# A change to a kernel

A Trainium2 kernel in raw Bass for eight cores. Each change is traced through the code before it is run; then its result is given, and at the end why.

## The inputs

From the reference program:

~~~python
D_MODEL = 1024
BATCH = 8
SEQ = 4096
DEPTH = 1
DEC_BATCH = 128
DEC_SEQ = 8
PAST_LEN = 16384
PAGE_SIZE = 128
MIX_WIDTH = D_MODEL
HG_WIDTH = MIX_WIDTH // 2
HG_EXPAND = 128
HG_HEADS = HG_WIDTH // HG_EXPAND
HG_DK = HG_EXPAND
HG_DV = HG_WIDTH // HG_HEADS
HG_CHUNK = 32
SWA_WIDTH = MIX_WIDTH - HG_WIDTH
SWA_HEAD_DIM = 64
SWA_Q_HEADS = SWA_WIDTH // SWA_HEAD_DIM
SWA_KV_HEADS = 2
SWA_GROUP = SWA_Q_HEADS // SWA_KV_HEADS
WINDOW = 128
SWA_SCALE = SWA_HEAD_DIM ** -0.5
D_FF = 4 * D_MODEL
EPS = 1e-6
IN_SPLITS = (HG_WIDTH, HG_WIDTH, HG_WIDTH, HG_WIDTH,
             SWA_Q_HEADS * SWA_HEAD_DIM, SWA_KV_HEADS * SWA_HEAD_DIM, SWA_KV_HEADS * SWA_HEAD_DIM)
N_IN = sum(IN_SPLITS)
kernel_name = 'hymba_hgrn2_swa_sink_decoder_step'
def setup_inputs(seed: int = 0) -> dict:
    key = jax.random.key(seed)
    ks = jax.random.split(key, 16)
    WB = min(WINDOW, PAST_LEN)
    nrm = jax.random.normal
    f32 = jnp.float32
    return {
        'x_prompt': nrm(ks[0], (BATCH, SEQ, D_MODEL), f32),
        'x_sample': nrm(ks[1], (DEC_BATCH, DEC_SEQ, D_MODEL), f32),
        'state_hgrn': 0.5 * nrm(ks[2], (DEPTH, DEC_BATCH, HG_HEADS, HG_DK, HG_DV), f32),
        'cache_swa_k': nrm(ks[3], (DEPTH, DEC_BATCH, WB, SWA_KV_HEADS, SWA_HEAD_DIM), f32),
        'cache_swa_v': nrm(ks[4], (DEPTH, DEC_BATCH, WB, SWA_KV_HEADS, SWA_HEAD_DIM), f32),
        'ln_mix': 1.0 + 0.02 * nrm(ks[5], (DEPTH, D_MODEL), f32),
        'w_in': nrm(ks[6], (DEPTH, D_MODEL, N_IN), f32) * D_MODEL ** -0.5,
        'lb_logits': 0.1 * nrm(ks[7], (DEPTH + 1, HG_HEADS * HG_DK), f32),
        'hg_norm': 1.0 + 0.02 * nrm(ks[8], (DEPTH, HG_DV), f32),
        'sinks': nrm(ks[9], (DEPTH, SWA_Q_HEADS), f32),
        'w_out': nrm(ks[10], (DEPTH, MIX_WIDTH, D_MODEL), f32) * MIX_WIDTH ** -0.5,
        'ln_mlp': 1.0 + 0.02 * nrm(ks[11], (DEPTH, D_MODEL), f32),
        'w_up': nrm(ks[12], (DEPTH, D_MODEL, D_FF), f32) * D_MODEL ** -0.5,
        'w_down': nrm(ks[13], (DEPTH, D_FF, D_MODEL), f32) * D_FF ** -0.5,
        'ln_final': 1.0 + 0.02 * nrm(ks[14], (D_MODEL,), f32),
    }
~~~

## The kernel

This version passes the check below. Parts that the changes do not touch are left out, as marked.

~~~python
import os
import numpy as np
import concourse.bass as bass
import concourse.mybir as mybir
from concourse.bass_utils import run_bass_kernel_spmd
F32 = mybir.dt.float32
BF16 = mybir.dt.bfloat16
AF = mybir.ActivationFunctionType
ALU = mybir.AluOpType
NCORES = 8
D = 1024
NT = 32
G = 4
NG = NT // G
NSLOT = 5
NCH = 24
EPS = 1e-6
W_DENSE = 0.25
W_ATT = 1.6
W_OUT = 0.6
W_WAIT = 3.0
W_SEQ = 1.2
PACE = 1.04
LEAD = 5
RIDE = 3
class Buf:
    __slots__ = ("ap", "w", "r", "al")
    def __init__(self, ap):
        self.ap = ap
        self.w = None
        self.r = {}
        self.al = ()
    def __getitem__(self, k):
        return self.ap[k]
class Eng:
    def __init__(self, h, semname):
        self.h = h
        self.semname = semname
        self.n = 0
        self.waited = {}
class Prog:
    def __init__(self, nc):
        self.nc = nc
        self.sems = {}
        self.dcnt = {}
        self.E = {}
        for name, h in (("pe", nc.tensor), ("act", nc.scalar), ("dve", nc.vector),
                        ("pool", nc.gpsimd), ("sp", nc.sync)):
            self.sems["e_" + name] = nc.alloc_semaphore("e_" + name)
            self.E[name] = Eng(h, "e_" + name)
    def dsem(self, name):
        if name not in self.sems:
            self.sems[name] = self.nc.alloc_semaphore(name)
            self.dcnt[name] = 0
        return name
    def _wait(self, e, tok):
        if tok is None:
            return
        sn, v = tok
        if e is self.E["pe"] and sn == "e_pe":
            return
        if e.waited.get(sn, 0) >= v:
            return
        e.h.wait_ge(self.sems[sn], v)
        e.waited[sn] = v
    def _deps(self, e, reads, writes):
        for b in reads:
            self._wait(e, b.w)
        for b in writes:
            self._wait(e, b.w)
            for sn, v in b.r.items():
                self._wait(e, (sn, v))
            for o in b.al:
                self._wait(e, o.w)
                for sn, v in o.r.items():
                    self._wait(e, (sn, v))
    @staticmethod
    def _mark(tok, reads, writes):
        sn, v = tok
        for b in reads:
            if b.r.get(sn, 0) < v:
                b.r[sn] = v
        for b in writes:
            b.w = tok
            b.r = {}
    def op(self, en, fns, reads=(), writes=()):
# ... lines 87 to 94 left out
        e.n += 1
        tok = (e.semname, e.n)
        self._mark(tok, reads, writes)
        return tok
    def dma(self, out, in_, reads=(), writes=(), sem=None, q="sp"):
        e = self.E[q]
        sem = sem + "_" + q
        self.dsem(sem)
        self._deps(e, reads, writes)
        ins = e.h.dma_start(out=out, in_=in_)
        ins.then_inc(self.sems[sem], 16)
        self.dcnt[sem] += 16
        tok = (sem, self.dcnt[sem])
        self._mark(tok, reads, writes)
        return tok
    def wait_engines(self, waiters, targets):
        for wn in waiters:
            e = self.E[wn]
            for tn in targets:
                t = self.E[tn]
                if t.n > 0:
                    self._wait(e, (t.semname, t.n))
class Carver:
    def __init__(self, pool_ap, nbytes, off=0):
        self.pool = pool_ap
        self.nbytes = nbytes
        self.off = off
        self.spans = []
    def take(self, free_shape, dt, parts=None):
# ... lines 124 to 126 left out
        assert self.off + nb <= self.nbytes, ("carve overflow", self.off, nb, self.nbytes)
        ap = self.pool[:, s:s + nb // 2]
        if dt == F32:
            ap = ap.bitcast(F32)
        if len(free_shape) > 1:
            names = "abcd"[:len(free_shape)]
            ap = ap.rearrange("p (%s) -> p %s" % (" ".join(names), " ".join(names)),
                              **{k: int(v) for k, v in zip(names, free_shape)})
        bufs = [Buf(ap)] if parts is None else [Buf(a) for a in parts(ap)]
        for b in bufs:
            self.spans.append((self.off, self.off + nb, b))
        self.off += (nb + 31) // 32 * 32
        return bufs[0] if parts is None else (bufs, ap)
def share(one, two):
    for a0, a1, a in one.spans:
        for b0, b1, b in two.spans:
            if a0 < b1 and b0 < a1:
                a.al = a.al + (b,)
                b.al = b.al + (a,)
class NS:
    pass
def build_program(worder=None, weights=None):
    record = worder is None
    wsum = {}
    WORDER = [] if record else list(worder)
    nc = bass.Bass("TRN2", target_bir_lowering=False, dynamic_dma_scratch_size=4096)
    P = Prog(nc)
    def din(name, shape, dt=F32):
        return nc.dram_tensor(name, list(shape), dt, kind="ExternalInput").ap()
    def dout(name, shape, dt=F32):
        return nc.dram_tensor(name, list(shape), dt, kind="ExternalOutput").ap()
    x_d = din("x", [NT * 128, D])
    xs_d = din("xs", [128, D])
    st_d = din("st", [16, 4, 128, 128])
    ck_d = din("ck", [16, 128, 128])
    cv_d = din("cv", [16, 128, 128])
    wall_d = din("wall", [NCH, 128, 4096])
# ... lines 164 to 178 left out
    wbf_d = nc.dram_tensor("wbf", [NCH, 128, 4096], BF16).ap()
    final_toks = []
    def wait_final():
        mx = {}
        for sn_, v_ in final_toks:
            mx[sn_] = max(mx.get(sn_, 0), v_)
        for sn_, v_ in mx.items():
            P._wait(P.E["sp"], (sn_, v_))
    def sb(name, free_shape, dt):
        return Buf(nc.alloc_sbuf_tensor("s_" + name, [128] + list(free_shape), dt)[:])
    C = NS()
# ... lines 190 to 213 left out
    NXS = 8
    XR = nc.alloc_sbuf_tensor("XR", [128, NXS * 2048], BF16)
# ... lines 216 to 219 left out
    NST = 8
    stat = [(sb("ssq%d" % i, [1], F32), sb("tv%d" % i, [1], F32), sb("rs%d" % i, [1], F32)) for i in range(NST)]
    class Cols:
        __slots__ = ("ap", "t")
        def __init__(self, ap, cut):
            self.ap = ap
            n = int(ap.shape[2])
            if cut == "cols":
                self.t = [Buf(ap[:, :, j * 128:(j + 1) * 128]) for j in range(n // 128)]
            else:
                self.t = [Buf(ap[:, k, :]) for k in range(8)]
        def __getitem__(self, k):
            return self.ap[k]
    xnT = Cols(sb("xnT", [8, 512], BF16).ap, "cols")
    hnTs = [Cols(sb("hnT%d" % i, [8, 512], BF16).ap, "cols") for i in range(2)]
    NKV = 8
# ... lines 236 to 239 left out
    Sall = nc.alloc_sbuf_tensor("Sst", [128, 512], F32)
    SB = Buf(Sall[:, :])
    S_bf = sb("S_bf", [512], BF16)
    omT = Cols(sb("omT", [8, 512], BF16).ap, "cols")
    aT = Cols(sb("aT", [8, 512], BF16).ap, "rows")
    wring = [sb("wr%d" % i, [8, 512], BF16) for i in range(NSLOT)]
    rl_p = [sb("rl%d" % i, [512], BF16) for i in range(2)]
    MBYTES = 30 * 1024 + 256
    M = nc.alloc_sbuf_tensor("M", [128, MBYTES // 2], BF16)
    UBYTES = 37 * 1024
    U = nc.alloc_sbuf_tensor("U", [128, UBYTES // 2], BF16)
    banks = [Buf(nc.alloc_psum_tensor("pb%d" % i, [128, 512], F32)[:]) for i in range(8)]
    pfreeq = list(range(8))
    def psum():
        assert pfreeq, "out of PSUM banks"
        return banks[pfreeq.pop(0)]
    def pfree(b):
        for i, bb in enumerate(banks):
            if bb is b:
                assert i not in pfreeq
                pfreeq.append(i)
                return
        raise AssertionError("not a bank")
    def pool1(fn, writes, reads=()):
        return P.op("pool", fn, reads=reads, writes=writes)
    cl = [(C.lbl, lbl_d), (C.hgn, hgn_d), (C.sinkT, sinkT_d), (C.esinkB, sinkB_d)]
    def const_loads():
        for b, d_ in cl:
            P.dma(b.ap, d_, writes=[b], sem="cst", q="act")
        ctok = ("cst_act", P.dcnt["cst_act"])
        for b, _ in cl:
            b.w = ctok
    def const_ops():
        pool1(lambda e: e.memset(C.ident[:, :], 0.0), [C.ident])
        pool1(lambda e: e.affine_select(out=C.ident[:, :], in_=C.ident[:, :], pattern=[[-1, 128]], base=0,
                                        channel_multiplier=1, compare_op=ALU.not_equal, fill=1.0), [C.ident])
        pool1(lambda e: e.memset(C.onesm[:, :], 1.0 / 128.0), [C.onesm])
        pool1(lambda e: e.memset(C.ones64[:, :], 1.0), [C.ones64])
        pool1(lambda e: e.memset(C.mhalf[:, :], -0.5), [C.mhalf])
        pool1(lambda e: e.memset(C.epsc[:, :], EPS), [C.epsc])
    def const_masks():
        pool1(lambda e: e.memset(C.smask[:, :], 1.0), [C.smask])
        pool1(lambda e: e.memset(C.smask[:, :].rearrange("p (c t) -> p c t", t=128)[:, :, 0:1], 0.0), [C.smask])
        pool1(lambda e: e.memset(C.swm_cur[:, :], 1.0), [C.swm_cur])
        pool1(lambda e: e.affine_select(out=C.swm_cur[:, :], in_=C.swm_cur[:, :], pattern=[[0, 4], [1, 128]], base=0,
                                        channel_multiplier=-1, compare_op=ALU.is_ge, fill=0.0), [C.swm_cur])
        pool1(lambda e: e.memset(C.swm_prev[:, :], 1.0), [C.swm_prev])
        pool1(lambda e: e.affine_select(out=C.swm_prev[:, :], in_=C.swm_prev[:, :], pattern=[[0, 4], [-1, 128]], base=-1,
                                        channel_multiplier=1, compare_op=ALU.is_ge, fill=0.0), [C.swm_prev])
        pool1(lambda e: e.memset(C.seqmask[:, :], 1.0), [C.seqmask])
        pool1(lambda e: e.affine_select(out=C.seqmask[:, :], in_=C.seqmask[:, :], pattern=[[-8, 16]], base=0,
                                        channel_multiplier=1, compare_op=ALU.is_ge, fill=0.0), [C.seqmask])
        pool1(lambda e: e.affine_select(out=C.seqmask[:, :], in_=C.seqmask[:, :], pattern=[[8, 16]], base=7,
                                        channel_multiplier=-1, compare_op=ALU.is_ge, fill=0.0), [C.seqmask])
        pool1(lambda e: e.memset(vS_all[:, :, :], 1.0), vS_t)
        pool1(lambda e: e.memset(Sall[:, :], 0.0), [SB])
        pool1(lambda e: e.memset(S_bf[:, :], 0.0), [S_bf])
    def const_gates():
# ... lines 298 to 301 left out
             reads=[C.lbl], writes=[C.dl])
        P.op("act", lambda e: e.activation(out=C.lb[:, :], in_=C.dl[:, :], func=AF.Sigmoid), reads=[C.dl], writes=[C.lb])
        P.op("dve", lambda e: e.tensor_scalar(out=C.oml[:, :], in0=C.lb[:, :], scalar1=-1.0, scalar2=1.0, op0=ALU.mult,
                                              op1=ALU.add), reads=[C.lb], writes=[C.oml])
        P.op("dve", lambda e: e.tensor_scalar(out=C.noml[:, :], in0=C.lb[:, :], scalar1=-1.0, scalar2=None, op0=ALU.add),
             reads=[C.lb], writes=[C.noml])
        P.op("dve", lambda e: e.tensor_scalar(out=C.homl[:, :], in0=C.oml[:, :], scalar1=0.5, scalar2=None, op0=ALU.mult),
             reads=[C.oml], writes=[C.homl])
        P.op("dve", lambda e: e.tensor_scalar(out=C.nhoml[:, :], in0=C.oml[:, :], scalar1=-0.5, scalar2=None, op0=ALU.mult),
             reads=[C.oml], writes=[C.nhoml])
        P.op("dve", lambda e: e.tensor_tensor(out=C.bfm[:, :], in0=C.lb[:, :], in1=C.homl[:, :], op=ALU.add),
             reads=[C.lb, C.homl], writes=[C.bfm])
    wslot_free = list(range(NSLOT))
    loaded = {}
    wr = {"next": 0, "use": 0}
    converted = set()
    wbfb = [Buf(None) for _ in range(NCH)]
    stores = []
    straight = []
    casts = []
    hold_back = []
    qc = {"conv": False}
    def store(one):
        cid, s_ = one[0], one[1]
        P.dma(wbf_d[cid], wring[s_].ap.rearrange("p a b -> p (a b)"), reads=[wring[s_]], writes=[wbfb[cid]],
              sem="ws%d" % s_)
    def flush_stores():
        while stores:
            store(stores.pop(0))
    def w_load(l):
        cid = WORDER[l]
        for t_ in [t_ for t_ in stores if wslot_free[0] == t_[1] or t_[0] == cid]:
            stores.remove(t_)
            store(t_)
        s_ = wslot_free.pop(0)
        loaded[l] = s_
        dst = wring[s_].ap.rearrange("p a b -> p (a b)")
        if cid in converted:
            P.dma(dst, wbf_d[cid], reads=[wbfb[cid]], writes=[wring[s_]], sem="wr%d" % s_)
        else:
            converted.add(cid)
            e = P.E["pool"]
            for tok in [hold_back.pop(0)] if hold_back else casts[-2:-1]:
                P._wait(e, tok)
            casts.append(P.dma(dst, wall_d[cid], writes=[wring[s_]], sem="wc%d" % s_, q="pool"))
            stores.append([cid, s_, 10])
    def convert():
        for cid in WORDER[wr["next"]:]:
            if cid not in converted:
                converted.add(cid)
                e = P.E["pool"]
                P._wait(e, ("e_pe", P.E["pe"].n))
                if len(straight) > 1:
                    P._wait(e, straight[-2])
                straight.append(P.dma(wbf_d[cid], wall_d[cid], writes=[wbfb[cid]], sem="cd%d" % (len(straight) % 2),
                                      q="pool"))
                return
    def w_prefetch(most=NCH):
        if record:
            return
        while wslot_free and wr["next"] < len(WORDER) and most > 0:
            w_load(wr["next"])
            wr["next"] += 1
            most -= 1
    tk = {"i": 0, "every": 3}
    def tick():
        tk["i"] += 1
        for t_ in stores:
            t_[2] -= 1
        if stores and stores[0][2] <= 0 and tk["i"] % 3 == 0:
            P._wait(P.E["sp"], ("e_pe", P.E["pe"].n))
            store(stores.pop(0))
        w_prefetch()
        if qc["conv"] and not record and tk["i"] % tk["every"] == 0:
            convert()
    def w_use(cid):
        u = wr["use"]
        wr["use"] += 1
        if record:
            WORDER.append(cid)
        else:
            assert WORDER[u] == cid, (u, cid, WORDER[u])
        if u not in loaded:
            assert wr["next"] == u
            w_load(u)
            wr["next"] += 1
        w_prefetch()
        return wring[loaded[u]], u
    def w_release(u):
        wslot_free.append(loaded.pop(u))
        w_prefetch()
    def carve():
        one = Carver(U[:, :], UBYTES)
        two = Carver(U[:, :], UBYTES)
        K = NS()
# ... lines 397 to 417 left out
        B = NS()
        B.TB = 512
        B.sample = False
        B.qtT = cvr.take([4, 512], BF16)
        B.ktT = cvr.take([4, 512], BF16)
# ... lines 423 to 429 left out
        T = NS()
        T.TB = 128
        T.sample = True
        B.sg4 = K.sg4
        B.G = K
        T.G = K
# ... lines 436 to 438 left out
        A = NS()
        A.TB = 512
        A.sample = False
        A.qtT = alt.take([4, 512], BF16)
        A.ktT = alt.take([4, 512], BF16)
# ... lines 444 to 449 left out
        A.G = NS()
        A.kt = K.kt_tok
        def over(cols, n):
            cv = Carver(cols.ap.rearrange("p a b -> p (a b)"), 8192)
            bufs = [cv.take([512], F32) for _ in range(n)]
            for b_ in bufs:
                b_.al = tuple(cols.t)
            for c_ in cols.t:
                c_.al = c_.al + tuple(bufs)
            return bufs
        A.sg4 = over(aT, 4)
        A.G.gt, A.G.kf, A.G.bt, A.G.Enb = over(xnT, 4)
# ... lines 462 to 481 left out
        T.xs = Buf(M[:, 0:2048].bitcast(F32))
        T.ckb.al = tuple(T.S0[0:2]) + (T.xs,)
        T.xs.al = tuple(T.S0[0:2]) + (T.ckb,)
# ... lines 485 to 497 left out
    def norm_stats(src, scrap):
        ssq, tv, rs = stat[stc["i"] % NST]
        stc["i"] += 1
        P.op("act", lambda e: e.activation(out=scrap[:, :], in_=src[:, :], func=AF.Square, accum_out=ssq[:, 0:1]),
             reads=[src], writes=[ssq, scrap])
        P.op("act", lambda e: e.activation(out=tv[:, :], in_=ssq[:, :], func=AF.Ln, scale=1.0 / D, bias=C.epsc[:, 0:1]),
             reads=[ssq, C.epsc], writes=[tv])
        P.op("act", lambda e: e.activation(out=rs[:, :], in_=tv[:, :], func=AF.Exp, scale=-0.5), reads=[tv], writes=[rs])
        return rs
    def norm_pre(src, gain):
        assert xnb_free, "xnb ring exhausted"
        xb = xnb[xnb_free.pop(0)]
        rs = norm_stats(src, xb)
        P.op("dve", lambda e: e.scalar_tensor_tensor(out=xb[:, :], in0=src[:, :], scalar=rs[:, 0:1], in1=gain[:, :],
                                                     op0=ALU.mult, op1=ALU.mult), reads=[src, rs, gain], writes=[xb])
        return xb
    def norm_post(xb, dstT, j):
        bk = psum()
        bkb = bk.ap.bitcast(BF16)
        P.op("pe", [lambda e, k=k: e.transpose(bkb[:, k * 128:(k + 1) * 128], xb[:, k * 128:(k + 1) * 128], C.ident[:, :])
                    for k in range(8)], reads=[xb, C.ident], writes=[bk])
        P.op("dve", lambda e: e.tensor_copy(out=dstT[:, 0:8, j * 128:(j + 1) * 128],
                                            in_=bkb.rearrange("p (a b) -> p a b", a=8)), reads=[bk], writes=[dstT.t[j]])
        pfree(bk)
        for i_, b_ in enumerate(xnb):
            if b_ is xb:
                xnb_free.append(i_)
    def fm_mm(W, col0, srcT, TB, ncols=128):
        bk = psum()
        P.op("pe", [lambda e, k=k: e.matmul(bk[0:ncols, 0:TB], lhsT=W[:, k, col0:col0 + ncols], rhs=srcT[:, k, 0:TB],
                                            start=(k == 0), stop=(k == 7)) for k in range(8)],
             reads=[W] + srcT.t[0:TB // 128], writes=[bk])
        return bk
    def tm_mm(W, ncols, srcT, j, c0=0):
        bk = psum()
        P.op("pe", [lambda e, k=k: e.matmul(bk[:, 0:ncols], lhsT=srcT[:, k, j * 128:(j + 1) * 128], rhs=W[:, k, c0:c0 + ncols],
                                            start=(k == 0), stop=(k == 7)) for k in range(8)],
             reads=[W, srcT.t[j]], writes=[bk])
        return bk
    def xt_load(n):
        i_ = stc["x"] % 2
        stc["x"] += 1
        src = xs_d if n < 0 else x_d[n * 128:(n + 1) * 128, :]
        P.dma(xt[i_].ap, src, writes=[xt[i_]], sem="xt%d" % i_, q="pool" if n < 0 or n >= 3 * G else "sp")
        return xt[i_]
    def xnorm_steps(B, src, nxt):
        for j in range(B.TB // 128):
            xb = norm_pre(src(j), C.gmix)
            yield W_WAIT
            norm_post(xb, B.xnT, j)
            nxt(j)
            yield W_OUT
    def head_steps(parts, order="fqgsvk", take=w_use, give=w_release, beside=None):
        todo = [part for h in range(4) for B, _, _ in parts for part in gate(B, h)]
        past = set()
        def half_gate():
            if todo and "f" in past and "q" in past:
                todo.pop(0)()
        def proj_f(W, B, h):
            bk = fm_mm(W, h * 128, B.xnT, B.TB)
            dst = B.sg4[h]
            P.op("act", lambda e: e.activation(out=dst[:, 0:B.TB], in_=bk[:, 0:B.TB], func=AF.Tanh, scale=0.5), reads=[bk],
                 writes=[dst])
            pfree(bk)
        def proj_s(W, B, h, dst):
            bk = fm_mm(W, h * 128, B.xnT, B.TB)
            P.op("act", lambda e: e.activation(out=dst[:, h, :], in_=bk[:, 0:B.TB], func=AF.Silu), reads=[bk], writes=[dst])
            pfree(bk)
        def proj_l(W, B, g):
            bk = fm_mm(W, g * 128, B.xnT, B.TB)
            P.op("dve", lambda e: e.tensor_copy(out=B.qsT[:, g, :], in_=bk[:, 0:B.TB]), reads=[bk], writes=[B.qsT])
            pfree(bk)
        def proj_v(W, B, j):
            bk = tm_mm(W, 512, B.xnT, j)
            P.op("act", lambda e: e.copy(out=B.v_tok[:, j, :], in_=bk[:, :]), reads=[bk], writes=[B.v_tok])
            pfree(bk)
        def proj_k(W, B, tiles):
            TB = B.TB
            bk = fm_mm(W, 0, B.xnT, TB)
            s0_ = kv_slot(tiles[0])
            P.op("act", lambda e: e.copy(out=kT_all[:, s0_ * 128:s0_ * 128 + TB], in_=bk[:, 0:TB]), reads=[bk],
                 writes=kT_t[s0_:s0_ + TB // 128])
            pfree(bk)
        def proj_kv(W, B, j, n):
            ns = kv_slot(n)
            if n < NT - 1:
                bk = tm_mm(W, 128, B.xnT, j, 128)
                P.op("dve", lambda e: e.tensor_copy(out=vS_t[ns].ap, in_=bk[:, 0:128].rearrange("p (a b) -> p a b", a=2)),
                     reads=[bk], writes=[vS_t[ns]])
            else:
                bk = tm_mm(W, 256, B.xnT, j)
                both = K.sg4[0]
                P.op("act", lambda e: e.copy(out=both[:, 0:256], in_=bk[:, 0:256]), reads=[bk], writes=[both])
                P.op("dve", lambda e: e.tensor_copy(out=vS_t[ns].ap, in_=both[:, 128:256].rearrange("p (a b) -> p a b", a=2)),
                     reads=[both], writes=[vS_t[ns]])
                kd, vd = (ks_d[:, 120:128, :], vs_d[:, 120:128, :]) if B.sample else (kp_d, vp_d)
                final_toks.append(P.dma(kd, both[:, 0:128], reads=[both], sem="kvo"))
                final_toks.append(P.dma(vd, both[:, 128:256], reads=[both], sem="kvo"))
            pfree(bk)
        cids = {"q": 0, "g": 1, "f": 2, "s": 3, "v": 4, "k": 5}
        for sec in order:
            cid = cids[sec]
            W, u = take(cid)
            if sec in "fqgs":
                for h in range(4):
                    for B, _, _ in parts:
                        if sec == "f":
                            proj_f(W, B, h)
                        elif sec == "s":
                            proj_l(W, B, h)
                            half_gate()
                        else:
                            proj_s(W, B, h, B.qtT if sec == "q" else B.sgT)
                        if beside is not None and sec == "s":
                            next(beside, None)
                        yield W_DENSE * B.TB / 512
            elif sec == "v":
                for B, tiles, _ in parts:
                    for j, n in enumerate(tiles):
                        proj_v(W, B, j)
                        half_gate()
                        if beside is not None:
                            next(beside, None)
                        yield W_DENSE
            else:
                for B, tiles, _ in parts:
                    proj_k(W, B, tiles)
                    half_gate()
                    yield W_DENSE
                    for j, n in enumerate(tiles):
                        proj_kv(W, B, j, n)
                        half_gate()
                        yield W_DENSE / 2
            past.add(sec)
            give(u)
        while todo:
            half_gate()
    def kv_slot(n):
        return NKV if n == NT else n % NKV
    def gate(B, h):
        TB = B.TB
        nt = TB // 128
        sg = B.sg4[h]
        gt, kf, bt, Enb = B.G.gt, B.G.kf, B.G.bt, B.G.Enb
        def open_():
            P.op("act", lambda e: e.activation(out=gt[:, 0:TB], in_=sg[:, 0:TB], func=AF.Ln, scale=C.homl[:, h:h + 1],
                                               bias=C.bfm[:, h:h + 1]), reads=[sg, C.homl, C.bfm], writes=[gt])
            P.op("dve", lambda e: e.tensor_scalar(out=kf[:, 0:TB], in0=sg[:, 0:TB], scalar1=C.nhoml[:, h:h + 1],
                                                  scalar2=C.homl[:, h:h + 1], op0=ALU.mult, op1=ALU.add),
                 reads=[sg, C.nhoml, C.homl], writes=[kf])
            P.op("dve", lambda e: e.tensor_tensor_scan(out=bt[:, 0:TB], data0=B.smask[:, 0:TB], data1=gt[:, 0:TB], initial=0.0,
                                                       op0=ALU.mult, op1=ALU.add), reads=[B.smask, gt], writes=[bt])
        def close_():
            P.op("act", lambda e: e.activation(out=Enb[:, 0:TB], in_=bt[:, 0:TB], func=AF.Exp, scale=-1.0), reads=[bt],
                 writes=[Enb])
            P.op("act", lambda e: e.activation(out=bt[:, 0:TB], in_=bt[:, 0:TB], func=AF.Exp), reads=[Enb], writes=[bt])
            P.op("dve", lambda e: e.tensor_tensor(out=B.ktT[:, h, :], in0=kf[:, 0:TB], in1=Enb[:, 0:TB], op=ALU.mult),
                 reads=[kf, Enb], writes=[B.ktT])
            P.op("dve", lambda e: e.tensor_tensor(out=B.qtT[:, h, :], in0=B.qtT[:, h, :], in1=bt[:, 0:TB], op=ALU.mult),
                 reads=[bt], writes=[B.qtT])
            nd, step, last = (16, 8, 7) if B.sample else (nt, 128, 127)
            P.op("act", lambda e: e.copy(out=B.dec[:, h * nd:(h + 1) * nd],
                                         in_=bt[:, 0:TB].rearrange("p (s i) -> p s i", i=step)[:, :, last]),
                 reads=[bt], writes=[B.dec])
        return open_, close_
    def hg_front(B, j):
        cs = slice(j * 128, (j + 1) * 128)
        bkA = psum()
        P.op("pe", [lambda e, h=h: e.matmul(bkA[:, h * 128:(h + 1) * 128], lhsT=B.ktT[:, h, cs], rhs=B.qtT[:, h, cs],
                                            start=True, stop=True) for h in range(4)],
             reads=[B.ktT, B.qtT], writes=[bkA])
        if B.sample:
# ... lines 670 to 683 left out
    def hg_square(bkO):
        P.op("act", lambda e: e.activation(out=K.sqn[:, :], in_=bkO[:, :], func=AF.Square), reads=[bkO], writes=[K.sqn])
    def hg_norm_out(B, j, bkO):
        cs = slice(j * 128, (j + 1) * 128)
        bkM = psum()
        P.op("pe", lambda e: e.matmul(bkM[:, :], lhsT=C.onesm[:, :], rhs=K.sqn[:, :], start=True, stop=True),
             reads=[C.onesm, K.sqn], writes=[bkM])
        P.op("act", lambda e: e.activation(out=K.lnv[:, :], in_=bkM[:, :], func=AF.Ln, bias=C.epsc[:, 0:1]),
# ... lines 692 to 701 left out
    def state_step(st_ap, bufs, bkP, B, nd, i):
        dcb = B.dec[:, :].rearrange("p (h n) -> p h n", h=4)[:, :, i:i + 1] if B.sample else \
            B.dec[:, 0:4 * nd].rearrange("p (h n) -> p h n", h=4)[:, :, i:i + 1]
        dcb = dcb.to_broadcast([128, 4, 128])
        P.op("dve", lambda e: e.tensor_tensor(out=K.St[:, :], in0=bkP[:, :], in1=st_ap, op=ALU.add), reads=[bkP] + bufs,
             writes=[K.St])
        pfree(bkP)
        P.op("dve", lambda e: e.tensor_tensor(out=st_ap.rearrange("p (h v) -> p h v", h=4),
                                              in0=K.St[:, :].rearrange("p (h v) -> p h v", h=4), in1=dcb, op=ALU.mult),
             reads=[K.St, B.dec], writes=bufs)
    def hg_state(B, j):
# ... lines 713 to 716 left out
        for h in range(4):
            hs = slice(h * 128, (h + 1) * 128)
            fns.append(lambda e, h=h, hs=hs: e.matmul(bkO[:, hs], lhsT=B.v_tok[:, j, hs], rhs=K.ATm[:, hs], start=True,
                                                      stop=False))
            fns.append(lambda e, h=h, hs=hs: e.matmul(bkO[:, hs], lhsT=S_bf[:, hs], rhs=B.qtT[:, h, cs], start=False,
                                                      stop=True))
        P.op("pe", fns, reads=[B.v_tok, K.ATm, S_bf, B.qtT], writes=[bkO])
        bkP = psum()
        P.op("pe", [lambda e, hs=slice(h * 128, (h + 1) * 128): e.matmul(bkP[:, hs], lhsT=B.kt[:, hs],
                                                                         rhs=B.v_tok[:, j, hs], start=True, stop=True)
                    for h in range(4)], reads=[B.kt, B.v_tok], writes=[bkP])
        hg_square(bkO)
# ... lines 729 to 745 left out
    def swa_pv(kv, pts):
        bk = psum()
        fns = []
        for g in range(4):
            for i, (ks, pt) in enumerate(pts):
                fns.append(lambda e, g=g, i=i, ks=ks, pt=pt: e.matmul(
                    bk[:, g * 65:(g + 1) * 65], lhsT=pt[:, g * 128:(g + 1) * 128], rhs=vS_all[:, ks, kv * 65:(kv + 1) * 65],
                    start=(i == 0), stop=(i == len(pts) - 1)))
        P.op("pe", fns, reads=[pt for _, pt in pts] + [vS_t[ks] for ks, _ in pts], writes=[bk])
        return bk
# ... lines 756 to 769 left out
    def swa_out(B, j):
        cs = slice(j * 128, (j + 1) * 128)
        bk = psum()
        bkb = bk.ap.bitcast(BF16)
        P.op("pe", [lambda e, g=g: e.transpose(bkb[:, g * 128:(g + 1) * 128], K.oS[:, g * 128:(g + 1) * 128], C.ident[:, :])
                    for g in range(4)], reads=[K.oS, C.ident], writes=[bk])
        P.op("act", lambda e: e.copy(out=B.omT[:, 4:8, cs], in_=bkb[:, 0:512].rearrange("p (a b) -> p a b", a=4)),
             reads=[bk], writes=[B.omT.t[j]])
        pfree(bk)
    ptc = {"i": 0}
    def swa_st(B, rows, ks, qrhs, mask):
        bkS = psum()
        P.op("pe", lambda e: e.matmul(bkS[:, :], lhsT=kT_all[rows, ks * 128:(ks + 1) * 128], rhs=qrhs, start=True,
# ... lines 783 to 810 left out
    def attention_items(B, tiles):
        hgO, cur, prv, bks = {}, {}, {}, {}
        def cs(j):
            return slice(j * 128, (j + 1) * 128)
        def front(j):
            hg_front(B, j)
        def state(j):
            hgO[j] = hg_state(B, j)
        def score(j):
            cur[j] = swa_pair(B, kv_slot(tiles[j]), cs(j), C.swm_cur)
        def score_prev(j):
            prv[j] = swa_pair(B, kv_slot(tiles[j] - 1), cs(j), C.swm_prev)
        def gnorm(j):
            hg_norm_out(B, j, hgO.pop(j))
        def pv(j):
            bks[j] = [swa_pv(kv, [cur[j][kv]] + ([prv[j][kv]] if j in prv else [])) for kv in range(2)]
        def snorm(j):
            swa_norm(bks.pop(j))
        def sout(j):
            swa_out(B, j)
# ... lines 831 to 835 left out
        return [(f.__name__, k, f) for f, k in order if k <= last and (f is not score_prev or tiles[k] > 0)]
    def back_steps(parts, xn, tails, ready=lambda: True):
        pend = []
        def post():
            if pend:
                xb0, hn0, j0 = pend.pop(0)
                norm_post(xb0, hn0, j0)
        def out_tile(B, slot, hn, j):
            if not hold:
                hold.extend([w_use(6), w_use(7)])
            for nh in range(2):
                out_mm(B, hold[nh][0], nh, j, slot)
                yield W_OUT
            pend.append((norm_pre(slot, C.gmlp), hn, j))
        def pull(gen):
            w = next(gen, None)
            return [] if w is None else [w]
# ... lines 853 to 905 left out
    def out_mm(B, W, nh, j, xs_):
        bk = psum()
        P.op("pe", [lambda e, k=k: e.matmul(bk[:, :], lhsT=B.omT[:, k, j * 128:(j + 1) * 128], rhs=W[:, k, :],
                                            start=(k == 0), stop=(k == 7)) for k in range(8)],
             reads=[B.omT.t[j], W], writes=[bk])
        P.op("dve", lambda e: e.tensor_tensor(out=xs_[:, nh * 512:(nh + 1) * 512], in0=bk[:, :],
                                              in1=xs_[:, nh * 512:(nh + 1) * 512], op=ALU.add), reads=[bk], writes=[xs_])
        pfree(bk)
    def sample_masks(T):
        pool1(lambda e: e.memset(T.smask[:, :], 1.0), [T.smask])
        pool1(lambda e: e.memset(T.smask[:, :].rearrange("p (c t) -> p c t", t=8)[:, :, 0:1], 0.0), [T.smask])
        pool1(lambda e: e.memset(T.cmask[:, :], 1.0), [T.cmask])
        for pat, cm in (([[8, 16], [1, 8]], -1), ([[-8, 16], [0, 8]], 1)):
            pool1(lambda e, pat=pat, cm=cm: e.affine_select(out=T.cmask[:, :], in_=T.cmask[:, :], pattern=pat, base=0,
                                                            channel_multiplier=cm, compare_op=ALU.is_ge, fill=0.0),
                  [T.cmask])
        pool1(lambda e: e.memset(T.swm_c[:, :], 1.0), [T.swm_c])
        pool1(lambda e: e.affine_select(out=T.swm_c[:, :], in_=T.swm_c[:, :], pattern=[[-1, 8]], base=-1,
                                        channel_multiplier=1, compare_op=ALU.is_ge, fill=0.0), [T.swm_c])
    def cache_load(T):
        for dst, src, sem in ((T.ckb, ck_d, "sck"), (T.cvb, cv_d, "scv")):
            for c4 in range(4):
                P.dma(dst.ap[:, c4 * 4:(c4 + 1) * 4, :], src[c4 * 4:(c4 + 1) * 4].rearrange("s k c -> k s c"),
                      writes=[dst] if c4 == 0 else [], sem=sem, q="pool")
            dst.w = (sem + "_pool", P.dcnt[sem + "_pool"])
    def sample_caches(T):
        for c4 in range(4):
            bk = psum()
            bkb = bk.ap.bitcast(BF16)
            P.op("pe", [lambda e, i=i: e.transpose(bkb[:, i * 128:(i + 1) * 128], T.ckb[:, c4 * 4 + i, :], C.ident[:, :])
                        for i in range(4)], reads=[T.ckb, C.ident], writes=[bk])
            P.op("act", lambda e, bkb=bkb, c4=c4: e.copy(out=T.kcT[:, c4 * 4:(c4 + 1) * 4, :],
                                                         in_=bkb[:, 0:512].rearrange("p (a b) -> p a b", a=4)), reads=[bk],
                 writes=[T.kcT])
            pfree(bk)
            yield W_SEQ
    def sample_attention(T):
        TS = kv_slot(NT)
        st = NS()
        def front():
            hg_front(T, 0)
            st.bkO = psum()
            P.op("pe", [lambda e, h=h: e.matmul(st.bkO[:, h * 128:(h + 1) * 128], lhsT=T.v_tok[:, 0, h * 128:(h + 1) * 128],
                                                rhs=K.ATm[:, h * 128:(h + 1) * 128], start=(h == 0), stop=False,
                                                skip_group_check=True) for h in range(4)],
                 reads=[T.v_tok, K.ATm], writes=[st.bkO])
        def load(seq):
            s0 = T.S0[seq % 4]
            P.dma(s0.ap.rearrange("p (h v) -> p h v", h=4), st_d[seq].rearrange("h d v -> d h v"), writes=[s0],
                  sem="sc%d" % (seq % 4), q="act")
        def stage_a(seq):
            s0 = T.S0[seq % 4]
            s0b = T.S0b[seq % 2]
            ktm = T.ktm[seq % 2]
            P.op("act", lambda e: e.copy(out=s0b[:, :], in_=s0[:, :]), reads=[s0], writes=[s0b])
            P.op("dve", lambda e: e.tensor_scalar(out=ktm[:, :], in0=T.kt[:, :], scalar1=C.seqmask[:, seq:seq + 1],
                                                  scalar2=None, op0=ALU.mult), reads=[T.kt, C.seqmask], writes=[ktm])
# ... lines 963 to 975 left out
        def stage_b(seq, bkP):
            s0 = T.S0[seq % 4]
            state_step(s0[:, :], [s0], bkP, T, 16, seq)
            final_toks.append(P.dma(ss_d[seq].rearrange("h d v -> d h v"), s0.ap.rearrange("p (h v) -> p h v", h=4),
                                    reads=[s0], sem="sn%d" % (seq % 4), q="pool"))
            if 0 < seq < 13:
                load(seq + 3)
# ... lines 983 to 996 left out
        def norm():
            hg_square(st.bkO)
            hg_norm_out(T, 0, st.bkO)
# ... lines 1000 to 1030 left out
    def mlp_steps(parts):
        for q in range(4):
            for rr in range(2):
                W, u = w_use(8 + 2 * q + rr)
                for qq in range(4):
                    fl = rr * 4 + qq
                    for B, slots, hn, _ in parts:
                        TB = B.TB
# ... lines 1039 to 1074 left out
    def p8(xs_, yd):
        if not gf["loaded"]:
            gf["loaded"] = True
            P.dma(C.gfin.ap, gfin_d, writes=[C.gfin], sem="gfin", q="pool")
        i_ = xnb_free.pop(0)
        xnb_free.append(i_)
        rs = norm_stats(xs_, xnb[i_])
        P.op("dve", lambda e: e.scalar_tensor_tensor(out=xs_[:, :], in0=xs_[:, :], scalar=rs[:, 0:1], in1=C.gfin[:, :],
                                                     op0=ALU.mult, op1=ALU.mult), reads=[rs, C.gfin], writes=[xs_])
        i_ = [k for k, b in enumerate(xres) if b is xs_]
        final_toks.append(P.dma(yd, xs_.ap, reads=[xs_], sem="yx%d" % (i_[0] if i_ else NXS), q="pool"))
    def interleave(key, genA, genB, lead, early=0.0, pace=PACE):
        done = {"a": 0.0, "b": 0.0}
        total = (weights or {}).get(key, {"a": 7.0, "b": 60.0} if key == "p" else {"a": 1.0, "b": 1.0})
        ok = {"a": True, "b": True}
        def step(which, gen):
            w = next(gen, None)
            tick()
            if w is None:
                ok[which] = False
            else:
                done[which] += w
        for _ in range(lead):
            step("a", genA)
        a0 = done["a"]
        while ok["a"] or ok["b"]:
            fa = (done["a"] - a0) / max(1e-6, total["a"] - a0 - early)
            fb = done["b"] / max(1e-6, total["b"])
            if ok["b"] and (fb <= fa * pace or not ok["a"]):
                step("b", genB)
            else:
                step("a", genA)
        wsum[key] = done
    def chain(*gens):
        for g_ in gens:
            for w in g_:
                yield w
    K, B, T, A = carve()
    def load_x(n):
        b_ = xres[n % NXS]
        P.dma(b_.ap, x_d[n * 128:(n + 1) * 128, :], writes=[b_], sem="x%d" % (n % NXS), q="pool" if n >= 3 * G else "sp")
        return b_
    def main_schedule():
        xs = {}
        def gtiles(g):
            return list(range(g * G, (g + 1) * G))
        def head(g):
            BB = A if g == 1 else B
            parts = [(BB, gtiles(g), None)]
            if g == RIDE:
                parts.append((T, [NT], None))
                cache_load(T)
            return head_steps(parts)
        xq = []
        xahead = list(range(2 * G, (RIDE + 1) * G)) + [-1] + list(range((RIDE + 1) * G, NT))
        def xnorms(g):
            t0 = g * G
            if g == RIDE:
                sample_masks(T)
            def nxt(j):
                if xahead:
                    xq.append(xt_load(xahead.pop(0)))
            gen = xnorm_steps(B, lambda j: xq.pop(0), nxt)
            return chain(gen, xnorm_steps(T, lambda j: xq.pop(0), nxt)) if g == RIDE else gen
        def back(g, xn, tails, ready=lambda: True):
            BB = A if g == 1 else B
            parts = [(BB, gtiles(g), xs[g], hnTs[(g + 1) % 2])]
            if g == RIDE:
                parts.append((T, [NT], [T.xs], T.hnT))
            return back_steps(parts, xn, tails, ready)
        def second(g):
            if g + 1 >= NG:
                return
            xn = xnorms(g + 2) if g + 2 < NG else iter(())
            tails = []
            for w in back(g + 1, xn, tails):
                yield w
            if g + 2 < NG:
                for _ in xn:
                    yield W_WAIT
                for k, w in enumerate(head(g + 2)):
                    yield w
                    if k >= 1:
                        w = next(tails[0], None)
                        if w is not None:
                            yield W_OUT
            for w in tails[0]:
                yield w
        def second_norms():
            q_ = [norm_pre(xs[1][0], C.gmix), norm_pre(xs[1][1], C.gmix)]
            yield W_OUT
            for j in range(G):
                norm_post(q_.pop(0), A.xnT, j)
                if j + 2 < G:
                    q_.append(norm_pre(xs[1][j + 2], C.gmix))
                yield W_OUT
        def start_tail(tails):
            yield W_WAIT
            for w in tails[0]:
                yield w
        xs[0] = [load_x(n) for n in gtiles(0)]
        P.op("pool", lambda e: e.memset(stat[0][1][:, :], 1.0), writes=[stat[0][1]])
        P.op("act", lambda e: e.activation(out=stat[0][0][:, :], in_=stat[0][1][:, :], func=AF.Square), reads=[stat[0][1]],
             writes=[stat[0][0]])
        P.dma(C.gmix.ap, gmix_d, writes=[C.gmix], sem="gmix", q="act")
        const_loads()
        hold_back.extend([xs[0][0].w, xs[0][G - 1].w])
        const_ops()
        w_prefetch(1)
        const_masks()
        w_prefetch(1)
        if casts:
            w_prefetch(1)
            P._wait(P.E["sp"], casts[2])
        xs[1] = [load_x(n) for n in gtiles(1)]
        w_prefetch()
        xbs = []
        for j in range(G):
            xbs.append(norm_pre(xs[0][j], C.gmix))
            if j > 0:
                norm_post(xbs.pop(0), xnT, j - 1)
        norm_post(xbs.pop(0), xnT, G - 1)
        const_gates()
        P.dma(C.gmlp.ap, gmlp_d, writes=[C.gmlp], sem="gmlp", q="act")
        held = {}
        def hold_on(cid):
            held[cid] = w_use(cid)
            return held[cid]
        def keep(u):
            if 2 in held and held[2][1] == u:
                w_release(held.pop(2)[1])
        norms1 = second_norms()
        for _ in head_steps([(B, gtiles(0), None)], take=hold_on, give=keep, beside=norms1):
            tick()
        for _ in norms1:
            tick()
        qc["conv"] = True
        tk["every"] = 16
        tails = []
        given = []
        def give_up(u):
            w_release(u)
            given.append(u)
        interleave("p", head_steps([(A, gtiles(1), None)], order="qgsfvk",
                                   take=lambda cid: held.pop(cid) if cid in held else w_use(cid), give=give_up),
                   chain(back(0, iter(()), tails, lambda: len(given) >= 3), start_tail(tails)), 4, pace=1.4)
        qc["conv"] = False
        xq.extend([xt_load(xahead.pop(0)), xt_load(xahead.pop(0))])
        for g in range(NG):
            if g + 2 < NG:
                xs[g + 2] = [None] * G
            if g == RIDE + 1:
                final_toks.append(P.dma(ks_d[:, 0:120, :], ck_d[:, 8:128, :], sem="kvc"))
                final_toks.append(P.dma(vs_d[:, 0:120, :], cv_d[:, 8:128, :], sem="kvc"))
            parts = [(B, xs[g], hnTs[(g + 1) % 2], y_d[g * G * 128:(g + 1) * G * 128, :])]
            if g == RIDE:
                parts.append((T, [T.xs], T.hnT, ys_d))
            interleave(g, mlp_steps(parts), second(g), LEAD if g + 1 < NG else 0,
                       5.0 if g + 2 >= NG else 0.0)
    main_schedule()
    wait_final()
    P.wait_engines(["sp"], ["act", "dve", "pool", "pe"])
    return nc, WORDER, wsum
def _chunk_k(a):
    return np.ascontiguousarray(a.reshape(8, 128, 512).transpose(1, 0, 2)).reshape(128, 4096)
def _build_wall(w_in, w_out, w_up, w_down):
    zq, zf, zi, zg = w_in[:, 0:512], w_in[:, 512:1024], w_in[:, 1024:1536], w_in[:, 1536:2048]
    sq, sk, sv = w_in[:, 2048:2560], w_in[:, 2560:2688], w_in[:, 2688:2816]
    sqP = np.concatenate([np.concatenate([sq[:, g * 64:(g + 1) * 64], sq[:, (4 + g) * 64:(5 + g) * 64]], axis=1)
# ... lines 1244 to 1254 left out
def _make_in_maps(x_prompt, x_sample, state_hgrn, cache_swa_k, cache_swa_v, ln_mix, w_in, lb_logits, hg_norm, sinks,
# ... lines 1256 to 1269 left out
    for c in range(NCORES):
        in_maps.append({
            "x": x_prompt[c],
            "xs": np.ascontiguousarray(x_sample[16 * c:16 * (c + 1)].reshape(128, D)),
            "st": state_hgrn[0, 16 * c:16 * (c + 1)],
            "ck": np.ascontiguousarray(cache_swa_k[0, 16 * c:16 * (c + 1)].reshape(16, 128, 128)),
# ... lines 1276 to 1279 left out
def kernel(x_prompt, x_sample, state_hgrn, cache_swa_k, cache_swa_v, ln_mix, w_in, lb_logits, hg_norm, sinks,
# ... lines 1281 to 1287 left out
    R = res.results
    y_prompt = np.stack([R[c]["y"] for c in range(NCORES)], axis=0).reshape(8, 4096, D)
    y_sample = np.concatenate([R[c]["ys"].reshape(16, 8, D) for c in range(NCORES)], axis=0)
    sp = np.stack([R[c]["sp"] for c in range(NCORES)], axis=0)[None]
    kp = np.stack([R[c]["kp"].reshape(128, 2, 64) for c in range(NCORES)], axis=0)[None]
    vp = np.stack([R[c]["vp"].reshape(128, 2, 64) for c in range(NCORES)], axis=0)[None]
    ss = np.concatenate([R[c]["ss"] for c in range(NCORES)], axis=0)[None]
    ks = np.concatenate([R[c]["ks"].reshape(16, 128, 2, 64) for c in range(NCORES)], axis=0)[None]
    vs = np.concatenate([R[c]["vs"].reshape(16, 128, 2, 64) for c in range(NCORES)], axis=0)[None]
    out = (y_prompt, y_sample, sp, kp, vp, ss, ks, vs)
    return tuple(np.ascontiguousarray(o, dtype=np.float32) for o in out)
~~~

## The check

Each version is built for the chip and then run in the instruction-level simulator with its race detector on. The run must end, and the outputs must be finite and agree with the reference within bounds. A version can fail by a data race, a semaphore race, a deadlock, NaN or inf, wrong values, a read of memory that it has not written, or a refusal by the build. The simulator fills memory that was never written with NaN and refuses most reads of bytes that still belong to an earlier tile.

## Change 1, to the kernel above

~~~diff
--- before.py
+++ after.py
@@ -56,6 +56,9 @@
     def _wait(self, e, tok):
         if tok is None:
             return
+        if len(tok) > 2:
+            self._wait(e, tok[0:2])
+            tok = tok[2:]
         sn, v = tok
         if e is self.E["pe"] and sn == "e_pe":
             return
@@ -320,11 +323,11 @@
     straight = []
     casts = []
     hold_back = []
-    qc = {"conv": False}
+    once = []
+    qc = {"conv": False, "thin": False}
     def store(one):
         cid, s_ = one[0], one[1]
-        P.dma(wbf_d[cid], wring[s_].ap.rearrange("p a b -> p (a b)"), reads=[wring[s_]], writes=[wbfb[cid]],
-              sem="ws%d" % s_)
+        P.dma(rows(wbf_d, cid), flat(wring[s_], cid), reads=[wring[s_]], writes=[wbfb[cid]], sem="ws%d" % s_)
     def flush_stores():
         while stores:
             store(stores.pop(0))
@@ -335,16 +338,29 @@
             store(t_)
         s_ = wslot_free.pop(0)
         loaded[l] = s_
-        dst = wring[s_].ap.rearrange("p a b -> p (a b)")
         if cid in converted:
-            P.dma(dst, wbf_d[cid], reads=[wbfb[cid]], writes=[wring[s_]], sem="wr%d" % s_)
-        else:
-            converted.add(cid)
-            e = P.E["pool"]
+            P.dma(flat(wring[s_], cid), rows(wbf_d, cid), reads=[wbfb[cid]], writes=[wring[s_]], sem="wr%d" % s_)
+            return
+        e = P.E["pool"]
+        for half in range(2):
             for tok in [hold_back.pop(0)] if hold_back else casts[-2:-1]:
                 P._wait(e, tok)
-            casts.append(P.dma(dst, wall_d[cid], writes=[wring[s_]], sem="wc%d" % s_, q="pool"))
-            stores.append([cid, s_, 10])
+            casts.append(P.dma(flat(wring[s_], cid, half), rows(wall_d, cid, half), writes=[wring[s_]] if half == 0 else [],
+                               sem="wc%d_%d" % (s_, half), q="pool"))
+        wring[s_].w = casts[-2] + casts[-1]
+        if qc["thin"] and cid not in once and len(once) % 2 == 0:
+            once.append(cid)
+            return
+        once.append(cid)
+        converted.add(cid)
+        stores.append([cid, s_, 10])
+    def cut(ap, cid, half):
+        v = ap[:, 0:8, 0:256] if cid == 5 else ap
+        return v if half is None else v[:, 4 * half:4 * half + 4, :]
+    def flat(buf, cid, half=None):
+        return cut(buf.ap, cid, half)
+    def rows(dram, cid, half=None):
+        return cut(dram[cid].rearrange("p (a b) -> p a b", a=8), cid, half)
     def convert():
         for cid in WORDER[wr["next"]:]:
             if cid not in converted:
@@ -608,16 +624,12 @@
                             half_gate()
                         else:
                             proj_s(W, B, h, B.qtT if sec == "q" else B.sgT)
-                        if beside is not None and sec == "s":
-                            next(beside, None)
                         yield W_DENSE * B.TB / 512
             elif sec == "v":
                 for B, tiles, _ in parts:
                     for j, n in enumerate(tiles):
                         proj_v(W, B, j)
                         half_gate()
-                        if beside is not None:
-                            next(beside, None)
                         yield W_DENSE
             else:
                 for B, tiles, _ in parts:
@@ -627,6 +639,8 @@
                     for j, n in enumerate(tiles):
                         proj_kv(W, B, j, n)
                         half_gate()
+                        if beside is not None:
+                            next(beside, None)
                         yield W_DENSE / 2
             past.add(sec)
             give(u)
@@ -1178,16 +1192,15 @@
              writes=[stat[0][0]])
         P.dma(C.gmix.ap, gmix_d, writes=[C.gmix], sem="gmix", q="act")
         const_loads()
-        hold_back.extend([xs[0][0].w, xs[0][G - 1].w])
+        hold_back.extend([xs[0][G - 2].w, xs[0][G - 1].w])
         const_ops()
         w_prefetch(1)
         const_masks()
         w_prefetch(1)
         if casts:
-            w_prefetch(1)
-            P._wait(P.E["sp"], casts[2])
+            w_prefetch()
+            P._wait(P.E["sp"], casts[8])
         xs[1] = [load_x(n) for n in gtiles(1)]
-        w_prefetch()
         xbs = []
         for j in range(G):
             xbs.append(norm_pre(xs[0][j], C.gmix))
@@ -1209,7 +1222,7 @@
         for _ in norms1:
             tick()
         qc["conv"] = True
-        tk["every"] = 16
+        tk["every"] = 9
         tails = []
         given = []
         def give_up(u):
@@ -1217,8 +1230,9 @@
             given.append(u)
         interleave("p", head_steps([(A, gtiles(1), None)], order="qgsfvk",
                                    take=lambda cid: held.pop(cid) if cid in held else w_use(cid), give=give_up),
-                   chain(back(0, iter(()), tails, lambda: len(given) >= 3), start_tail(tails)), 4, pace=1.4)
+                   chain(back(0, iter(()), tails, lambda: len(given) >= 3), start_tail(tails)), 0, pace=1.25)
         qc["conv"] = False
+        qc["thin"] = True
         xq.extend([xt_load(xahead.pop(0)), xt_load(xahead.pop(0))])
         for g in range(NG):
             if g + 2 < NG:
~~~

### Trace

1. The diff, in order.
   - `_wait`: accepts a token longer than two entries and waits both pairs.
   - `once`, `qc["thin"]`: new Python state. `store` now uses `rows`/`flat`.
   - `w_load`: two cast DMAs per chunk, sems `wc{s}_0` and `wc{s}_1`, a 4-tuple in `wring[s_].w`, and a branch that skips the store.
   - `cut`/`flat`/`rows`: half views; chunk 5 is cut to columns 0:256.
   - `head_steps`: `beside` moves from sections s and v to k.
   - `main_schedule`: `hold_back` takes tiles 2 and 3; all slots are prefetched before the `casts[8]` wait; `every` 9; lead 0 and pace 1.25 for "p"; `thin` on afterwards.

2. Token shape. `casts[-2] + casts[-1]` gives for slot 0 `("wc0_0_pool",16,"wc0_1_pool",16)`. `_wait` takes `tok[0:2]` recursively, then continues with `tok[2:]`, so both waits are issued. Does anything else unpack `b.w`? `_deps` passes `b.w` to `_wait` whole. `_mark` unpacks only the new token, and `b.r` holds pairs from engine ops and single DMAs. `casts` and `straight` hold pairs. `op` has hidden lines; no printed line breaks on four entries.

3. Is half 1 ordered behind the old readers of the slot? Half 0 has `writes=[wring[s_]]`, so the Pool queue waits the old `w` and every reader before issuing. Half 1 has `writes=[]`, but it is issued later from the same queue, whose waits are already past. The halves write rows 0:4 and 4:8, disjoint bytes. `_mark` on half 0 clears `r` and sets `w`; the line after the loop replaces `w` by both tokens before any reader is emitted. Closed.

4. Semaphore sharing. The Trainium skill's DMA page warns that two DMAs in flight on one semaphore can satisfy each other's wait. `wc0_0` and `wc0_1` are separate, at 16 each. The next cast into slot 0 goes to 32 only after Pool has waited the old `w`: both pairs directly, or, if a `wr0` load came between, the token of a load that itself waited both on SP. So no wait can be met by the wrong increment. With ten `wc` names instead of five, the printed names stay far below 256.

5. First trips. `hold_back` has two entries. The first `w_load` (cid 2, slot 0): half 0 waits x tile 2, half 1 waits x tile 3. Second load (cid 0, slot 1): half 0 sees two casts and waits `casts[0]`; half 1 waits `casts[1]`. Then `w_prefetch()` fills slots 2, 3, 4 with cids 1, 3, 4: ten casts in all. Does `casts[8]` exist? Indices run 0..9, and 8 is cid 4's first half. In the recording run `w_prefetch` returns at once, `casts` is empty and the branch is skipped. SP waits `wc4_0_pool` at 16, already emitted on Pool; Pool waits x tiles 2 and 3, emitted earlier on SP, older casts and its own earlier const ops. No cycle.

6. Sixth load. After section f, slot 0 is released and cid 5 loads. `stores` still may hold `[2,0,..]`; the scan sees `wslot_free[0] == 0` and emits that store first, reading `wring[0]` after both cast tokens. The cast of cid 5 then waits the `ws0_sp` reader token. Ordered.

7. Chunk 5 view. `cut` gives `[128,8,256]`, halves `[128,4,256]`, on both sides; `rows` splits 4096 into 8 by 512, matching `_chunk_k`. Who reads columns 256:512? `proj_k` uses columns 0:128, `proj_kv` uses 128:256 or 0:256. The store writes only 0:256 of `wbf_d[5]`, and the reload uses the same cut, so the unwritten DRAM is never read. `convert` writes a whole chunk, a superset. The cast stays on Pool, as the Trainium skill's DMA page demands for a dtype change. The runs of cid 5 are 128*4 = 512 per half, the count a `cache_load` piece also has on that queue.

8. Thin mode. Take an unconverted chunk with `len(once)` even: it is appended and the function returns, `converted` unchanged and no store queued. The next load of it is not in `converted`, so it is cast from `wall_d` again; it is in `once`, so it falls through, is marked converted and stored. A third load reads `wbf_d` with `reads=[wbfb[cid]]`, and a pending store of that cid is flushed first by `t_[0] == cid`. For odd `len(once)` the store happens on the first load. Can `wbf_d` be read before being written? Only `converted` permits that read, and it is set only with a queued store or in `convert`. Closed. A repeated cast into one slot waits both previous halves through the 4-tuple.

9. `convert` every 9 ticks: cd semaphores alternate and `straight[-2]` is waited before reuse. More conversions keep that order.

10. `beside`. `second_norms` has five yields; section k of group 0 steps it four times, and `for _ in norms1` drains the rest before "p". Group 1's q section reads `A.xnT` after that loop. `norm_pre` holds at most two xnb entries here. The storage of `A.xnT` is in left-out lines; the writes now fall later, through tracked Bufs. The gates of group 0 spanned the old writes as well as the new ones, and no printed line shows an overlap.

11. Lead 0. At start `fa = 0`, `fb = 0`, so genB steps first. Its attention reads group 0's q, k, v, emitted already. Do slots run out? q, g, s, v, k occupy five slots in `held`; cid 2 and cids 6, 7 need three, and `ready` is `len(given) >= 3`, reached after A's section s. Head weight to that point is 3.0 of 5.75, 0.52, so genB is near 0.65, against (3-1)/4.75*1.4 = 0.59 earlier. The default weight of 60 for b is mostly attention. The use of `ready` is in left-out lines of `back_steps`; the printed slots, two held plus three freed, suffice. The recorded order and the second run share these rules; that part of `kernel` is left out.

12. Deadlock in general: each wait names an increment already emitted, and every queue follows emission order, so neither the new SP wait nor the double wait can form a cycle.

13. Weighing. No certain fault was met. The riskiest new access is the second half cast, issued with no `writes`; half 0's waits on the same Pool queue and `wring[s_].w = casts[-2] + casts[-1]` close it. Remaining doubt sits in the hidden `ready` logic under lead 0 and in hidden aliases of `A.xnT`. The forecast is a pass.

Verdict before the run: it passes the check (chance of passing: 85 in 100).

### Result

The version passed the check. It also gave the right result on a Trainium2 chip.

## Why change 1 passed

A near version failed with a semaphore race:

~~~text
SemaphoreRace: Pool (I-85) waits for semaphore $111 wc0_pool >= 16, which can be met by Pool (I-65) (incremented it to 16) and also by Pool (I-67) (incremented it to 32): on hardware the wait may pass after either.
~~~

From that version to this one:

~~~diff
--- before.py
+++ after.py
@@ -57,4 +57,7 @@
         if tok is None:
             return
+        if len(tok) > 2:
+            self._wait(e, tok[0:2])
+            tok = tok[2:]
         sn, v = tok
         if e is self.E["pe"] and sn == "e_pe":
@@ -344,6 +347,6 @@
                 P._wait(e, tok)
             casts.append(P.dma(flat(wring[s_], cid, half), rows(wall_d, cid, half), writes=[wring[s_]] if half == 0 else [],
-                               sem="wc%d" % s_, q="pool"))
-        wring[s_].w = casts[-1]
+                               sem="wc%d_%d" % (s_, half), q="pool"))
+        wring[s_].w = casts[-2] + casts[-1]
         if qc["thin"] and cid not in once and len(once) % 2 == 0:
             once.append(cid)
~~~

The easiest place to break was the pair of half casts that fill one ring slot on the Pool queue. The pacing loop waits the last cast but one: at the second load, half 0 waits `casts[0]`, the first half of slot 0, while the second half may still be in flight.

In the near version both halves used `"wc%d" % s_`, so the count went to 16 and then 32. The message says Pool's wait for `wc0_pool >= 16` can be met by I-65 or by I-67. The message does not name the source lines, but the code does: the first two DMAs on `wc0_pool` are the two halves of the first load, and the only token with 16 that Pool waits for is `casts[0]`, so I-85 is this pacing wait. The DMA page of the Trainium skill gives the reason: two DMAs in flight on one semaphore can fill each other's count, so an in-flight transfer that is waited for alone needs its own.

`sem="wc%d_%d" % (s_, half)` gives each half its own semaphore. Here a slot's readers wait on both: `wring[s_].w = casts[-2] + casts[-1]` holds two pairs and `_wait` takes them in turn. The next cast into that slot waits for both directly, or for a reload that itself waited for both, before either count rises again.

Half 1 has an empty `writes`, but half 0's waits precede it on the same queue and the halves cover different rows.

The trace in hindsight. Step 4 decided it, with the `casts[0]` wait of step 5. Step 10 is false in "spanned the old writes as well as the new ones". Group 0 has 4 heads times 2 = 8 gate parts; section s pops four and section v four, so none is left in section k, where `beside` now runs. The new writes of `A.xnT` come after those gates. Step 11 rested on the left-out `ready` logic and guessed that the weight of 60 is mostly attention; step 10 left the storage of `A.xnT` open. The pass settles both doubts for this schedule in the simulator, and the chip run gave the right result as well.

To carry over. When one DMA into a buffer is split into two that are in flight together, check that each part has its own semaphore wherever one part is waited for alone, pacing waits included, and that the buffer's readers wait for both parts.
